# A change to a kernel

A Trainium2 kernel in Tile. Each change is traced through the code before it is run; then its result is given, and at the end why.

## The inputs

From the reference program:

~~~python
D_MODEL = 1024
BATCH = 1
SEQ = 1024
DEPTH = 2
GRID_W = 64
CTX_LEN = 256
N_MIXERS = 2
EPS = 1e-6
RET_HEADS = 4
RET_DK = 256
RET_DV = 512
RET_QK = RET_HEADS * RET_DK
RET_V = RET_HEADS * RET_DV
RET_IN = 2 * RET_QK + 2 * RET_V
RET_CHUNK = 128
ROPE_BASE = 10000.0
LRU_WIDTH = 1280
LRU_BLOCKS = 10
LRU_BW = LRU_WIDTH // LRU_BLOCKS
CONV_W = 4
LRU_C = 8.0
N_RET = (DEPTH + 1) // 2
N_LRU = DEPTH // 2
kernel_name = "hybrid_retention_rglru_prefix_dit"
_drawn_inputs = setup_inputs
def setup_inputs(seed: int = 0) -> dict:
    key = jax.random.key(seed)
    ks = jax.random.split(key, 24)
    f32 = jnp.float32
    nrm = lambda k, shape, s: jax.random.normal(k, shape, f32) * s
    x = nrm(ks[0], (BATCH, SEQ, D_MODEL), 1.0)
    c = nrm(ks[1], (BATCH, D_MODEL), 1.0)
    ctx = nrm(ks[2], (BATCH, CTX_LEN, D_MODEL), 1.0)
    c_ctx = nrm(ks[3], (D_MODEL,), 1.0)
    mod_w = nrm(ks[4], (DEPTH, D_MODEL, 3 * D_MODEL), D_MODEL ** -0.5)
    mod_b = nrm(ks[5], (DEPTH, 3 * D_MODEL), 0.02)
    norm_pre = 1.0 + nrm(ks[6], (DEPTH, D_MODEL), 0.02)
    norm_post = 1.0 + nrm(ks[7], (DEPTH, D_MODEL), 0.02)
    ret_w_in = nrm(ks[8], (N_RET, D_MODEL, RET_IN), D_MODEL ** -0.5)
    base = jnp.log1p(-(2.0 ** (-5.0 - jnp.arange(RET_HEADS, dtype=f32))))
    ret_log_decay = base * (1.0 + nrm(ks[9], (N_RET, 2, RET_HEADS), 0.1))
    ret_gn = 1.0 + nrm(ks[10], (N_RET, RET_V), 0.02)
    ret_w_out = nrm(ks[11], (N_RET, RET_V, D_MODEL), RET_V ** -0.5)
    lru_w_in = nrm(ks[12], (N_LRU, D_MODEL, 2 * LRU_WIDTH), D_MODEL ** -0.5)
    lru_conv_w = nrm(ks[13], (N_LRU, CONV_W, LRU_WIDTH), CONV_W ** -0.5)
    lru_conv_b = nrm(ks[14], (N_LRU, LRU_WIDTH), 0.01)
    lru_w_a = nrm(ks[15], (N_LRU, 2, LRU_BLOCKS, LRU_BW, LRU_BW), LRU_BW ** -0.5)
    lru_b_a = nrm(ks[16], (N_LRU, 2, LRU_WIDTH), 0.01)
    lru_w_x = nrm(ks[17], (N_LRU, 2, LRU_BLOCKS, LRU_BW, LRU_BW), LRU_BW ** -0.5)
    lru_b_x = nrm(ks[18], (N_LRU, 2, LRU_WIDTH), 0.01)
    a_pow_c = jax.random.uniform(ks[19], (N_LRU, 2, LRU_WIDTH), f32, 0.9, 0.999)
    a_base = a_pow_c ** (1.0 / LRU_C)
    lru_lambda = jnp.log(a_base) - jnp.log1p(-a_base)
    lru_w_out = nrm(ks[20], (N_LRU, LRU_WIDTH, D_MODEL), LRU_WIDTH ** -0.5)
    return {"x": x, "c": c, "ctx": ctx, "c_ctx": c_ctx,
            "mod_w": mod_w, "mod_b": mod_b, "norm_pre": norm_pre, "norm_post": norm_post,
            "ret_w_in": ret_w_in, "ret_log_decay": ret_log_decay, "ret_gn": ret_gn, "ret_w_out": ret_w_out,
            "lru_w_in": lru_w_in, "lru_conv_w": lru_conv_w, "lru_conv_b": lru_conv_b,
            "lru_w_a": lru_w_a, "lru_b_a": lru_b_a, "lru_w_x": lru_w_x, "lru_b_x": lru_b_x,
            "lru_lambda": lru_lambda, "lru_w_out": lru_w_out}
def setup_inputs(seed=0):
    import zlib
    import numpy as np
    out = dict(_drawn_inputs(seed))
    spreads = {}
    factors = {'norm_pre': 2.705,
     'norm_post': 4.145,
     'ret_gn': 15.896,
     'lru_conv_b': 5.751,
     'lru_b_a': 64.0,
     'lru_b_x': 46.96}
    for name, (base, spread) in spreads.items():
        noise = np.random.default_rng([zlib.crc32(name.encode()), seed]).standard_normal(out[name].shape)
        drawn = base * np.exp(spread * noise) if base else spread * noise
        out[name] = __import__('jax').numpy.asarray(drawn.astype(out[name].dtype))
    for name, factor in factors.items():
        out[name] = (out[name] * factor).astype(out[name].dtype)
    return out
~~~

## The kernel

This version passes the check below. Parts that the changes do not touch are left out, as marked.

~~~python
from contextlib import ExitStack
import numpy as np
import concourse.bass as bass
import concourse.tile as tile
from concourse import mybir
from concourse._compat import with_exitstack
F = mybir.dt.float32
R = mybir.dt.float32r
BF = mybir.dt.bfloat16
AF = mybir.ActivationFunctionType
ALU = mybir.AluOpType
PSUM = bass.MemoryType.PSUM
DRAM = bass.MemoryType.DRAM
P = 128
D = 1024
KT = D // P
SEQ = 1024
# ... lines 18 to 23 left out
NB = 10
# ... lines 25 to 50 left out
def hybrid_kernel(ctx: ExitStack, tc: tile.TileContext, x, cx, cst, rope, par, ldec,
                  mod0, modw, wru, wro, wlx, wlg, wgt, wlo, out):
    nc = tc.nc
    V, A, G, T, S = nc.vector, nc.scalar, nc.gpsimd, nc.tensor, nc.sync
    def pool(name, stack=ctx, space=None, side="left"):
# ... lines 56 to 73 left out
    dog = dp.tile([P, 8, NB - 2, P], F, name="dog")
# ... lines 75 to 107 left out
        def at(self, i, g, k, n=1):
# ... lines 109 to 124 left out
    def w1_split(u, w, lo=0, hi=D, on=G, hi_on=A):
# ... lines 126 to 147 left out
    def pbank(name, bufs=6):
# ... lines 149 to 180 left out
    def modulated(xts, g, bank, alloc, on_y=None):
        for k in range(KT):
# ... lines 183 to 185 left out
            modulate(ps, y, g, k, on_y if on_y and k % 2 else V, V if k % 2 else G)
# ... lines 187 to 199 left out
    def mod_mul(acc, mw):
        for kt in range(KT):
            o, a = acc[:, kt % 2, :], act[:, kt, 0:1]
# ... lines 203 to 206 left out
        V.tensor_tensor(acc[:, 0, :], acc[:, 0, :], acc[:, 1, :], ALU.add)
    def mod_cols(ps, acc):
        for s_ in range(2):
            T.matmul(ps[:, 2 * s_:2 * s_ + 2], acc[:, 0, s_ * P:(s_ + 1) * P], ones[:, 0:2], start=True, stop=True)
# ... lines 211 to 220 left out
    def mod_step(k):
        accl[k] = sp_y().rearrange("p (a b) -> p a b", a=2)
        mod_mul(accl[k], mws.pop(k))
    def mod_close(k):
        ps = psa.tile([P, 512], F, tag=("kt", "md")[bool(k)], name="ps_c")
        mod_cols(ps, accl.pop(k))
        mod_done(k, ps[:, 0:1], ps[:, 2:3])
    def modulate0(k):
        t = xT[k // 4][:, k % 4, :]
        modulate(t, t, 0, k, A, V if k == 7 else G)
# ... lines 231 to 249 left out
    warm = psa.tile([P, 512], F, tag="md", name="warm")
    for i in range(WARM):
        if i == WARM // 2:
            ps0 = psa.tile([P, 512], F, tag="kt", name="ps_c")
            mod_cols(ps0, accl.pop(0))
# ... lines 255 to 283 left out
    split_a(4, on=V)
# ... lines 285 to 328 left out
    start_order.close()
# ... lines 330 to 335 left out
    def g_piece(pool_, h, u, g, w, tag, bufs, put=S.dma_start):
# ... lines 337 to 343 left out
    def finish_g(pool_, h, u, g, ps, tag, bufs, put=S.dma_start):
# ... lines 345 to 356 left out
    with ExitStack() as st:
        ep = None
        def mod_mul1(acc, mw, k, w):
            if k == 0:
                V.tensor_scalar(acc, mw, act[:, k, w:w + 1], None, ALU.mult)
            else:
                V.scalar_tensor_tensor(acc, mw, act[:, k, w:w + 1], acc, ALU.mult, ALU.add)
        def mod_vec(layer, kind, vecs):
            accs = [ep.tile([P, D], F, tag=f"acc{w}", name="acc") for w in vecs]
            for k in range(KT):
                mw = ep.tile([P, D], F, tag="mwl", name="mwl", bufs=2)
                S.dma_start(mw, modw[layer, k * P:(k + 1) * P, kind * D:(kind + 1) * D])
                for w, acc in zip(vecs, accs):
                    mod_mul1(acc, mw, k, w)
            return accs
        def mod_sum(layer, kind, vecs, accs, lo=0, n=D, then=None):
            m, k0 = n // P, lo // P
            ps = psa.tile([P, 512], F, tag="md", name="ps_m")
            ps = ps[:, 0:4 * m].rearrange("p (w b c) -> p w b c", w=2, c=2)
            for w, acc in enumerate(accs):
                for k in range(m):
                    T.matmul(ps[:, w, k], acc[:, k * P:(k + 1) * P], ones[:, 0:2], start=True, stop=True)
            if then:
                then(lambda: mod_cols_done(layer, kind, vecs, ps, m, k0))
            else:
                mod_cols_done(layer, kind, vecs, ps, m, k0)
# ... lines 383 to 394 left out
        def decays():
            ct = ep.tile([P, 3, 2 * C], F, name="ct")
            S.dma_start(ct, cst[:, C_RELF:C_POS].rearrange("p (a b) -> p a b", a=3))
            pos = ep.tile([P, 9], F, name="pos")
            S.dma_start(pos, cst[:, C_POS:C_END])
            lg = ep.tile([P, 2 * H], F, name="lg")
            S.dma_start(lg, ldec.partition_broadcast(P))
            V.scalar_tensor_tensor(lg, lg, -1.0, lg, ALU.mult, ALU.min)
            for h in range(H):
                lf, lb = lg[:, h:h + 1], lg[:, H + h:H + h + 1]
                m = ep.tile([P, 2 * C], F, tag="m", name="m", bufs=2)
# ... lines 406 to 408 left out
                G.tensor_tensor(m, m, ct[:, 2], ALU.add)
# ... lines 410 to 414 left out
        def rates():
            sm_ = ep.tile([P, 4, 2 * NB], F, name="spl")
# ... lines 417 to 443 left out
        def finish_kq(h, g, kq, pse):
# ... lines 445 to 457 left out
            G.tensor_tensor(o2[:, 0], r[0, 0], r[1, 1], ALU.subtract)
            G.tensor_tensor(o2[:, 1], r[1, 0], r[0, 1], ALU.add)
# ... lines 460 to 472 left out
        def v_stage(h, chunks, between=None):
            un = [w1_unit(h, 4 + u) for u in range(4)]
            for c in chunks:
# ... lines 476 to 478 left out
                ev = ep.tile([P, 2, DV], F, tag="ev", name="ev", bufs=2)
# ... lines 480 to 507 left out
        st0.close()
        ep = pool("evB", st, side="right")
        accs = [mod_vec(0, 0, (1,))]
        def next_mod():
            mod_sum(0, 0, (1,), accs.pop())
            accs.append(mod_vec(0, 1, (1,)))
# ... lines 514 to 516 left out
        def ep_s(dt=F, n=512):
            return ep.tile([P, n], dt, tag="sgu", name="y", bufs=3)
# ... lines 519 to 521 left out
        g_unit(ep, 0, 2, (0, 1))
        squares(xts, lambda: ep.tile([P, D], BF, tag="sgu", name="junk", bufs=3), rstd0[:, 8:10], range(2))
        norm_x(xts, rstd0[:, 8:10])
        mod_sum(0, 1, (1,), accs.pop())
        st.pop_all().close()
        evA_st.close()
        ep = pool("evS", st, side="right")
        def rr(name="rr", dt=F):
            return ep.tile([P, 512], dt, tag="rr", name=name, bufs=8)
        def cb(shape, dt=R, name="cb"):
            return ep.tile(shape, dt, tag="cb", name=name, bufs=6)
        raws_ = [0]
        def raw_w(h, u):
# ... lines 535 to 537 left out
            else:
                raw = ep.tile([P, D], F, tag="rw", name="raw", bufs=2)
            S.dma_start(raw, wru[h, u])
            return raw
        def store(n, dst, src):
            later(n, lambda: S.dma_start(dst, src))
        def unit_cb(h, u):
            raw, wh, wl = raw_w(h, u), cb([P, D]), cb([P, D])
            w1_split(u, (raw, wh, wl), on=(V, V, G)[u % 3])
# ... lines 547 to 560 left out
        def ctx_done(h, kind, u, ps, scale=1.0):
            o = rr("ctx").rearrange("p (a b) -> p a b", a=2)
# ... lines 563 to 565 left out
            else:
                A.activation(o, ps, AF.Copy, scale=scale)
                store(1, (dk if kind == "k" else dq)[h][0], o)
                if kind == "k":
                    later(4, lambda: keys(h, 0, (o[:, 0], o[:, 1])))
        waiting = []
        def later(n, fn):
            waiting.append([n, fn])
# ... lines 574 to 580 left out
        g_piece(ep, 0, 3, 0, w, "rr", 8)
        hT.alloc(2)
        modulated(xts, 2, pbank, rr)
        g_piece(ep, 0, 3, 1, w, "rr", 8)
# ... lines 585 to 588 left out
        for nm in ("T2", "T1", "T3", "T4"):
            prods[nm] = [big([P, 4, 512], R, nm) if nm == "T4" else
                         ep.tile([P, 4, 512], R, name=nm) if nm == "T3" and i else
                         wp.tile([P, 4, 512], R, tag="tw", name=nm, bufs=5) for i in range(2)]
        def sums(k):
# ... lines 594 to 597 left out
            G.tensor_tensor(y12, y22, y12, ALU.subtract)
            V.tensor_tensor(y22, y22, y11, ALU.subtract)
            G.tensor_tensor(y21, y21, y22, ALU.subtract)
            for nm, y, on in (("T2", y22, V), ("T1", y11, V), ("T3", y12, V), ("T4", y21, G)):
# ... lines 602 to 632 left out
        class Seven:
            ORDER = ("A11", "A12", "S2", "S1", "S3", "S4", "A22", "A21")
            LO = {"A11": 1, "A12": 1, "S2": 1, "S1": 1, "S3": 1, "S4": 1, "A22": 1, "A21": 1}
# ... lines 636 to 644 left out
            def prep(self, nm):
                on = (V, G)[self.LO[nm]]
                if self.v:
                    hi, lo = cb([P, D]), cb([P, D])
                else:
                    both = cb([P, 2, 512])
                    hi, lo = both[:, 0], both[:, 1]
                self.w[nm] = hi, lo
                for n in range(0, 512 * self.slots, 512):
                    a1, a2, b1, b2 = ([q[:, n:n + 512] for q in self.q] + [None] * 3)[:4]
                    src = {"A11": a1, "A12": a2, "A21": b1, "A22": b2}.get(nm)
                    if src is None:
                        if nm == "S4":
                            src = self.s2.pop(0)
                            V.tensor_tensor(src, a2, src, ALU.subtract)
                        else:
                            src = ep.tile([P, 512], F, tag="s", name="s", bufs=4)
                            if nm == "S3":
                                V.tensor_tensor(src, a1, b1, ALU.subtract)
                            else:
                                V.tensor_tensor(src, b1, b2, ALU.add)
                            if nm == "S2":
                                V.tensor_tensor(src, src, a1, ALU.subtract)
                                self.s2.append(src)
                    h_, l_ = hi[:, n:n + 512], lo[:, n:n + 512]
                    A.activation(h_, src, AF.Copy)
                    split_l(on, l_, src, h_)
            def banks(self, nm):
                return [pbank(nm) for _ in range(self.slots)]
            def mm(self, pss, nm, bt, first=True):
                w, x = self.w[nm], prods[bt]
                for b, ps in enumerate(pss):
                    for j in range(self.slots):
                        for k in range(4):
                            for i, (w_, x_) in enumerate(((0, 0), (0, 1), (1, 0))):
                                flags = dict(start=first and j == 0 and k == 0 and i == 0, stop=k == 3 and i == 2,
                                             skip_group_check=True)
                                if self.v:
                                    o = (2 * b + j) * P
                                    T.matmul(ps[:, j * C:(j + 1) * C], x[x_][:, k, o:o + P],
                                             w[w_][:, k * C:(k + 1) * C], **flags)
                                else:
                                    T.matmul(ps, w[w_][:, k * P:(k + 1) * P], x[x_][:, k, :], **flags)
            def ctx(self, e):
                ws = [self.w[nm] for nm in (("A11", "A12"), ("A21", "A22"))[e]]
                if self.v or e == 0:
                    self.px = pbank("ps_x").rearrange("p (a b) -> p a b", a=2)
                for j in range(self.slots):
                    for k in range(KT):
                        w, kk = ws[k // 4], k % 4
                        for i, (w_, x_) in enumerate(((0, 0), (0, 1), (1, 0))):
                            flags = dict(start=k == 0 and i == 0, stop=k == KT - 1 and i == 2)
                            if self.v:
                                T.matmul(self.px[:, j], hT.seg(x_, 2, k, j * P, P), w[w_][:, kk * C:(kk + 1) * C],
                                         **flags)
                            else:
                                T.matmul(self.px[:, e], w[w_][:, kk * P:(kk + 1) * P], hT.at(x_, 2, k)[:, 0, :],
                                         **flags)
                if self.v:
                    o = rr("ev").rearrange("p (a b) -> p a b", a=2)
                    A.activation(o, self.px, AF.Copy)
                    store(1, dv[self.h][0][:, :, e * C:(e + 1) * C], o)
                elif e:
                    ctx_done(self.h, self.kind, self.u - 8 if self.kind == "g" else self.u, self.px, self.scale)
            def keep(self, pss):
                out = []
                for ps in pss:
                    out.append(rr("keep"))
                    A.activation(out[-1], ps, AF.Copy, scale=self.scale)
                return out
            def plus(self, pss, kept):
                for ps, t in zip(pss, kept):
                    if self.scale == 1.0:
                        V.tensor_tensor(t, ps, t, ALU.add)
                    else:
                        V.scalar_tensor_tensor(t, ps, self.scale, t, ALU.mult, ALU.add)
                return kept
            def use(self, nm):
                if nm == "A11":
                    self.pa = self.banks("pa")
                    self.mm(self.pa, nm, "B11")
                    self.r1 = self.keep(self.pa)
                elif nm == "A12":
# ... lines 728 to 734 stand in the diff
                elif nm == "S1":
# ... lines 736 to 741 stand in the diff
                elif nm == "S4":
                    self.mm(self.pc, nm, "B22", False)
                    self.done(0, 1, self.plus(self.pc, self.u2))
                elif nm == "A22":
                    self.mm(self.pa, nm, "T4", False)
                    self.done(1, 0, self.pa)
                else:
                    self.ctx(1)
            def done(self, i, g, ts):
                h, raw = self.h, (i, g) == (1, 0)
                if self.kind == "v":
                    for b, t in enumerate(ts):
                        if raw:
                            t, ps = rr("ev"), t
                            A.activation(t, ps, AF.Copy)
                        store(1, dv[h][1 + 2 * g + b][:, :, i * C:(i + 1) * C], t.rearrange("p (a b) -> p a b", a=2))
                elif self.kind == "g":
                    o = rr("sgu") if raw else ts[0]
                    A.activation(o, ts[0], AF.Silu)
                    for j in range(2):
                        store(1, dg[h][1 + 2 * g + j][:, self.u - 8 + i, :], o[:, j * C:(j + 1) * C])
                else:
                    self.c[i, g] = ts[0]
                    if (0, g) in self.c and (1, g) in self.c:
                        self.rotate(g, self.c[0, g], self.c[1, g])
            def rotate(self, g, ce, co):
                dst = (dk if self.kind == "k" else dq)[self.h]
                cos, sin = (cs[:, t, g * 512:(g + 1) * 512] for t in range(2))
                t0, t1 = rr("rot"), rr("rot")
                c2 = co if g else rr("rot")
                s = 1.0 if g else self.scale
                V.tensor_tensor(t0, ce, cos, ALU.mult)
                V.scalar_tensor_tensor(t1, co, s, sin, ALU.mult, ALU.mult)
                V.tensor_tensor(ce, ce, sin, ALU.mult)
                V.scalar_tensor_tensor(c2, co, s, cos, ALU.mult, ALU.mult)
                G.tensor_tensor(t0, t0, t1, ALU.subtract)
                G.tensor_tensor(ce, ce, c2, ALU.add)
                for j in range(2):
                    for e, o in enumerate((t0, ce)):
                        store(2, dst[1 + 2 * g + j][:, e, :], o[:, j * C:(j + 1) * C])
                if self.kind == "k":
                    for j in range(2):
                        later(5 + j, lambda j=j: keys(self.h, 1 + 2 * g + j, [o[:, j * C:(j + 1) * C] for o in (t0, ce)]))
        work = [Seven(h, kind, u) for h in range(1, H) for kind, u in
                (("k", 0), ("q", 2), ("v", 4), ("g", 8), ("g", 10))[:3 if h == H - 1 else 5]]
        steps = [(w, nm) for w in work for nm in Seven.ORDER]
        MP = 256
        mods = [(l, kind, vecs, lo, MP) for l, kind, vecs in ((0, 2, (0, 1)), (1, 0, (0, 1)), (1, 1, (0, 1)), (1, 2, (0,)))
                for lo in range(0, D, MP)]
        mod_steps = [(m, k) for m in mods for k in range(KT + 1)]
        mod_raw = {}
        accs = {}
        def mod_load(i):
            (l, kind, vecs, lo, n), k = mod_steps[i]
            if k < KT:
                mod_raw[i] = ep.tile([P, n], F, tag="mwl", name="mwl", bufs=3)
                A.dma_start(mod_raw[i], modw[l, k * P:(k + 1) * P, kind * D + lo:kind * D + lo + n])
        def mod_do(i):
# ... lines 800 to 814 stand in the diff
        seven_order.enter_context(tc.manual_schedule())
        made, room, raws_free = 0, 6, 4
        held = []
        loads = [(w, i) for w in work for i in range(4 if w.v else 2)]
        def load_raws():
            nonlocal raws_free
            while loads and raws_free:
                w, i = loads.pop(0)
                w.load(i)
                raws_free -= 1
        def preps():
            nonlocal made, room, raws_free
            while made < len(steps):
                nw, nn = steps[made]
                need = {"A11": 1, "A12": 2}.get(nn, 4) if nw.v else 4
                if nw.slots > room or len(nw.q) < need:
                    break
                nw.prep(nn)
                room -= nw.slots
                made += 1
                if nn == "A21":
                    raws_free += 4 if nw.v else 2
            load_raws()
        load_raws()
        preps()
        for si, (w, nm) in enumerate(steps):
            if made <= si:
                preps()
            w.use(nm)
            if si == len(steps) - 4:
                gate0 = w1_unit(3, 8)
            if si == len(steps) - 2:
                for i in range(2):
                    t = big([P, 4, 512], R, "hT10")
                    S.dma_start(t.bitcast(F), dh[i])
# ... lines 850 to 865 stand in the diff
                        mod_load(mod_i + 2)
            assert si + 1 < len(steps) or mod_i == len(mod_steps)
        while waiting:
            tick()
    epa_st.close()
    p3 = ExitStack()
    p2 = ExitStack()
    b2p = pool("big2", p3, side="right")
    ra = pool("retA", p2, side="right")
    def big2(shape, dt, name):
        return b2p.tile(shape, dt, tag="big2", name=name, bufs=2)
    def raw2(name, src):
        raw = ra.tile([P, 2, C], F, tag="raw2", name=name, bufs=3)
        S.dma_start(raw, src)
        return raw
    def raw4(name):
        return ra.tile([P, D], F, tag="raw4", name=name, bufs=2)
    def raw_v(h, c):
        raw = raw4("vraw").rearrange("p (a b) -> p a b", a=2)
        S.dma_start(raw, dv[h][c])
        return raw
    def load_v(h, c, raw=None, on=None):
        raw = raw_v(h, c) if raw is None else raw
        vh = ra.tile([P, 2, DV], R, tag="vh", name="vh", bufs=2)
        vl = ra.tile([P, 2, DV], R, tag="vl", name="vl", bufs=2)
        A.activation(vh, raw, AF.Copy)
        split_l(on or G, vl, raw, vh)
        return vh, vl
    def split_qk(pool_, raw, nm, bufs, on=None):
        qh = pool_.tile([P, 2, C], R, tag=nm + "h", name=nm + "h", bufs=bufs)
        ql = pool_.tile([P, 2, C], R, tag=nm + "l", name=nm + "l", bufs=bufs)
        A.activation(qh, raw, AF.Copy)
        split_l(on or G, ql, raw, qh)
        return qh, ql
    def load_q(h, c, raw=None, on=None):
        return split_qk(ra, raw2("qraw", dq[h][c]) if raw is None else raw, "q", 2, on)
    def load_kd(h, d, c, raw=None):
        if raw is None:
            raw = raw2("ktraw", dkt[h][c])
        kd = (ra if d else rc).tile([P, 2, 2, DK], R, tag="kd", name="kd")
        kh, kl = kd[:, 0], kd[:, 1]
        for tt in range(2):
            A.activation(kh[:, tt], raw[:, tt], AF.Copy, scale=kdec(h, d, tt))
            V.scalar_tensor_tensor(kl[:, tt], raw[:, tt], kdec(h, d, tt), kh[:, tt].bitcast(F),
                                   ALU.mult, ALU.subtract)
        return kh, kl
    opart, stB, stF, spB, spF = {}, {}, {}, {}, {}
    def state_half(bank, h, d, st_, e, kk, vv):
        ps = bank("g")
        n = 0
        for tt in range(2):
            for a, b in ((0, 0), (0, 1), (1, 0)):
                T.matmul(ps, kk[a][:, tt, e * P:(e + 1) * P], vv[b][:, tt, :], start=n == 0, stop=n == 5)
                n += 1
        if st_["new"]:
            V.tensor_copy(st_["t"][:, e, :], ps)
        else:
            V.scalar_tensor_tensor(st_["t"][:, e, :], st_["t"][:, e, :], cd[:, h, d:d + 1], ps, ALU.mult, ALU.add)
    def state_of(table, h):
        if h not in table:
            table[h] = {"t": big2([P, 2, DV], F, "stB") if table is stB else rc.tile([P, 2, DV], F, name="stF"),
                        "new": True}
        else:
            table[h]["new"] = False
        return table[h]
    def state_both(d):
        both = big2([P, 2, 2, DV], R, "sB") if d else first_sf.pop() if first_sf else new_sf()
        return both[:, 0], both[:, 1]
    def new_sf():
        return rc.tile([P, 2, 2, DV], R, name="sF")
    first_sf = []
    def state_split(state, d):
        sh, sl = state_both(d)
        A.activation(sh, state, AF.Copy)
        split_l(V, sl, state, sh)
        return sh, sl
    def q_state(bank, qq, ss_, qt):
        ps = bank("qs")
        n = 0
        for e in range(2):
# ... lines 946 to 957 left out
    def back_step(bank, h, i):
        c = BC[i]
        if c:
            qq = bq.pop((h, i))
# ... lines 962 to 966 left out
        if c != 1:
            kk, vv = bkv.pop((h, i))
# ... lines 969 to 995 left out
    def fwd_load(h, c, raws=(None, None)):
# ... lines 997 to 1004 left out
        on = V if (h, c) == (0, 0) else G
# ... lines 1006 to 1030 left out
    psa_st.close()
    p1.close()
# ... lines 1033 to 1060 left out
    def out_proj(s, qt, later=False):
# ... lines 1062 to 1077 left out
        if later:
# ... lines 1079 to 1081 left out
    class Finish:
# ... lines 1083 to 1102 left out
        def gate(self):
# ... lines 1104 to 1106 left out
            G.tensor_tensor(self.y, self.y, self.xt, ALU.add)
        def store(self):
            if self.t >= 2:
                G.dma_start(dx1[self.t - 2], self.y)
# ... lines 1111 to 1115 left out
    def convert(c, xn, ks=range(0, KT, 2), lo_on=(V, G), bank=bank_a, later=False):
# ... lines 1117 to 1141 left out
        if later:
# ... lines 1143 to 1178 left out
    def within(s, qt):
# ... lines 1180 to 1186 left out
        if s.c:
            op = opart.pop((s.h, s.c, qt))
# ... lines 1189 to 1258 left out
    seven_order.close()
    for si, (h, c) in enumerate(seq[1:-5], 1):
# ... lines 1261 to 1268 left out
        if si > 1:
# ... lines 1270 to 1294 left out
        cur = fwd_load(*seq[si + 1])
# ... lines 1296 to 1312 left out
    for c in range(5):
# ... lines 1314 to 1320 left out
        pieces = [lambda k=k: convert(c - 3, xnl[c - 3], (k,), (G, G)) for k in range(0, KT, 2)] if c > 2 else []
        def piece():
            if pieces:
                pieces.pop(0)()
# ... lines 1325 to 1423 left out
    p2l.close()
# ... lines 1425 to 1427 left out
    def unit(src, tag, w=D, bufs=3, dst=None, on=G, raw=None):
# ... lines 1429 to 1462 left out
    split = convert(2, xnl[2], bank=bank_m, later=True)
# ... lines 1464 to 1484 left out
    p2s.close()
# ... lines 1486 to 1503 left out
    split = convert(3, xnl[3], (4, 6), later=True)
# ... lines 1505 to 1512 left out
    last_order.close()
    p2.close()
# ... lines 1515 to 1519 left out
    def stage_x(b, done=(), both=None):
        xrp = xrps[b % 2]
        for g in (2, 0, 1):
            if g not in done:
                project_x(b, g)
        xc = wt("xc")
        def cw(j):
            return prm[:, V_CW + 4 * b + j:V_CW + 4 * b + j + 1]
        for o, i, n in ((SEQ, SEQ + GAP, CTX), (0, 0, SEQ)):
            V.tensor_scalar(xc[:, o:o + n], xrp[:, i + 2:i + 2 + n], cw(2), prm[:, V_CB + b:V_CB + b + 1],
                            ALU.mult, ALU.add)
            for j in (0, 1, 3):
                V.scalar_tensor_tensor(xc[:, o:o + n], xrp[:, i + j:i + j + n], cw(j), xc[:, o:o + n],
                                       ALU.mult, ALU.add)
        xh, xl = both or [lp.tile([P, NTOK], R, tag=f"xc{i}", name=f"xc{i}") for i in "hl"]
        def split():
            A.activation(xh, xc, AF.Copy)
            split_l(V, xl, xc, xh)
        if both:
            return xc, (xh, xl), split
        split()
        return xc, (xh, xl)
    def stage_g(b):
        w = unit(wlg[b], "wx") if b else wlg0
        gs = lp.tile([P, SEQ], F, tag="gs", name="gs", bufs=3)
        for g in range(2):
            ps = proj(w, g) if b or g else psg0[:, 0:512]
            o = gs[:, g * 512:(g + 1) * 512]
            A.activation(o, ps, AF.Sigmoid)
            V.tensor_tensor(o, ps, o, ALU.mult)
        return gs
    def gate(b, q, wg, xx, alloc=wt):
        pg = bank_g()
        for g in range(3):
            for i, (w_, x_) in enumerate(((0, 0), (0, 1), (1, 0))):
                T.matmul(pg[:, GO[g]:GO[g] + GN[g]], wg[w_][:, q * P:(q + 1) * P],
                         xx[x_][:, GO[g]:GO[g] + GN[g]], start=i == 0, stop=i == 2)
        d, isx = divmod(q, 2)
        bcol = (V_BX if isx else V_BA) + d * NB + b
        s = alloc(f"gate{q}")
        A.activation(s, pg[:, 0:NTOK], AF.Sigmoid, bias=prm[:, bcol:bcol + 1])
        return s
    def decay(b, gates, allocs=(wt, wt), between=None):
        ats = []
        for d in range(2):
            r = gates[2 * d]
            at = allocs[d]("a")
            col = d * NB + b
            A.activation(at, r, AF.Exp, scale=spc[:, 1, col:col + 1])
            A.activation(r, r, AF.Tanh, scale=spc[:, 0, col:col + 1])
            ats.append(at)
            if d == 0 and between:
                between()
        return ats
    def weigh(d, ats, gates):
        r, qd = gates[2 * d], wt("qd")
        G.tensor_tensor(qd, ats[d], ats[d], ALU.mult)
        V.scalar_tensor_tensor(r, qd, 1.0, r, ALU.add, ALU.mult)
    def stage_r1(b, xc, xx):
        wg = wgs.pop(b)
        gates = [gate(b, q, wg, xx) for q in range(4)]
        ats = decay(b, gates)
        for d in range(2):
            weigh(d, ats, gates)
            G.tensor_tensor(gates[2 * d + 1], gates[2 * d + 1], xc, ALU.mult)
        return ats, gates
    def stage_r2(b, ats, gates, gs, on=G):
        for d in range(2):
            A.activation(gates[2 * d], gates[2 * d], AF.Sqrt)
        hs = []
        for d in range(2):
            at, qd, hh = ats[d], gates[2 * d], gates[2 * d + 1]
            V.tensor_tensor(qd, qd, hh, ALU.mult)
            def dr(a, lo, hi):
                return a[:, lo:hi][:, ::-1] if d else a[:, lo:hi]
            V.tensor_tensor_scan(dr(hh, SEQ, NTOK), dr(at, SEQ, NTOK), dr(qd, SEQ, NTOK), 0.0, ALU.mult, ALU.add)
            last = hh[:, SEQ:SEQ + 1] if d else hh[:, NTOK - 1:NTOK]
            V.tensor_tensor_scan(dr(hh, 0, SEQ), dr(at, 0, SEQ), dr(qd, 0, SEQ), last, ALU.mult, ALU.add)
            hs.append(hh)
        hsum = hs[0][:, 0:SEQ]
# ... lines 1600 to 1606 stand in the diff
    load_wg(0)
    for b in range(NB - 1):
        x_[b] = stage_x(b, (2, 0) if b < 2 else ())
        if b >= 2:
            stage_r2(b - 2, *r_.pop(b - 2), g_[b - 2])
            store_g(b - 2, g_.pop(b - 2))
        g_[b] = stage_g(b)
        if b:
            r_[b - 1] = stage_r1(b - 1, *x_.pop(b - 1))
            load_wg(b)
    wl_ = {}
    def raw_op():
        return op_.tile([P, D], F, tag="raw", name="raw", bufs=2)
    def load_wl(k, hi=A, lo=V, raw=None):
        w = big([P, 2, D], R, "wl")
        raw = raw_op() if raw is None else raw
        S.dma_start(raw, wlo[k * P:(k + 1) * P, :])
        wl_[k] = w
        return lambda: split_wl(w, raw, hi, lo)
    def split_wl(w, raw, hi, lo):
        if hi is A:
            A.activation(w[:, 0, :], raw, AF.Copy)
        else:
            hi.tensor_copy(w[:, 0, :], raw)
        split_l(lo, w[:, 1, :], raw, w[:, 0, :])
    ogs = {}
    def load_og(t, lo=V):
        n = NB - 2
        both = big2([P, 2, n, P], R, "ogA")
        og = op_.tile([P, n, P], F, tag="ograw", name="og")
        S.dma_start(og, dog[:, t])
        A.activation(both[:, 0], og, AF.Copy)
        split_l(lo, both[:, 1], og, both[:, 0])
        for k in range(n):
            ogs[t, k] = both[:, 0, k, :], both[:, 1, k, :]
    def split_g(b, gs):
        both = [op_.tile([P, SEQ], R, tag="og89", name="og89", bufs=4) for _ in range(2)]
        A.activation(both[0], gs, AF.Copy)
        split_l(V, both[1], gs, both[0])
        for t in range(8):
            ogs[t, b] = tuple(o[:, t * P:(t + 1) * P] for o in both)
    def mm4(py, t, k, ns=range(2)):
        for i, (o_, w_) in enumerate(((0, 0), (0, 1), (1, 0))):
            for n in ns:
                T.matmul(py[n], ogs[t, k][o_], wl_[k][:, w_, n * 512:(n + 1) * 512],
                         start=k == 0 and i == 0, stop=k == NB - 1 and i == 2)
    fp = None
    def finish(t, py, step=D):
        xr = fp.tile([P, D], F, tag="xr", name="xr", bufs=2)
        S.dma_start(xr, dx1[t])
        ss = fp.tile([P, 2], F, tag="ss", name="ss", bufs=2)
        z = fp.tile([P, D], F, tag="z", name="z", bufs=2)
        for n in range(2):
            junk = fp.tile([P, 512], BF, tag="junk", name="junk", bufs=2)
            A.activation(junk, py[n], AF.Square, accum_out=ss[:, n:n + 1])
            V.tensor_tensor(z[:, n * 512:(n + 1) * 512], py[n], gn1[:, n * 512:(n + 1) * 512], ALU.mult)
        V.tensor_tensor(ss[:, 0:1], ss[:, 0:1], ss[:, 1:2], ALU.add)
        rms_rstd(ss[:, 0:1])
        for lo in range(0, D, step):
            hi = lo + step
            V.scalar_tensor_tensor(z[:, lo:hi], z[:, lo:hi], ss[:, 0:1], xr[:, lo:hi], ALU.mult, ALU.add)
            S.dma_start(out[0, t * P:(t + 1) * P, lo:hi], z[:, lo:hi])
    def bank_p():
        py = py4.tile([P, 2, 512], F, tag="py", name="py", bufs=3)
        return [py[:, n, :] for n in range(2)]
    xw9 = [big([P, NTOK + 4 * P], R, "xw9") for _ in range(2)]
    xc9, xx9, split9 = stage_x(NB - 1, (), [t[:, :NTOK] for t in xw9])
    stage_r2(NB - 3, *r_.pop(NB - 3), g_[NB - 3])
    store_g(NB - 3, g_.pop(NB - 3))
    gs9 = stage_g(NB - 1)
    tail = ExitStack()
    tail.enter_context(tc.manual_schedule())
    py_st = ExitStack()
    wg, (xc8, xx) = wgs.pop(NB - 2), x_.pop(NB - 2)
    raws = [big([P, 2, D], F, "raws") for _ in range(2)]
    wst_b = [load_wl(0, A, V, raws[0][:, 0])]
    raw9 = wraws.tile([P, 4 * P], F, tag="raw", name="raw", bufs=2)
    S.dma_start(raw9, wgt[NB - 1])
    wst_b += [load_wl(k, V if k == 1 else A, V, raws[k // 2][:, k % 2]) for k in range(1, 4)]
    w9 = [t[:, NTOK:] for t in xw9]
# ... lines 1687 to 1691 left out
    G.tensor_tensor(gates8[1], gates8[1], xc8, ALU.mult)
# ... lines 1693 to 1695 left out
    G.tensor_tensor(gates8[3], gates8[3], xc8, ALU.mult)
    wst.close()
# ... lines 1698 to 1709 left out
    G.tensor_tensor(gates9[1], gates9[1], xc9, ALU.mult)
# ... lines 1711 to 1715 left out
    G.tensor_tensor(gates9[3], gates9[3], xc9, ALU.mult)
    for k in range(4, K1):
        wst_b[k]()
    px_st.close()
# ... lines 1720 to 1727 left out
    load_wl(K1, lo=G)()
# ... lines 1729 to 1731 left out
    for t in range(1, 4):
# ... lines 1733 to 1735 left out
        if t == 1:
            for d in range(2):
                weigh(d, ats9, gates9)
            load_og(3, G)
# ... lines 1740 to 1744 left out
    lst.close()
    for k in range(K1, NB):
        for t in range(4):
            mm4(pys[t], t, k)
    tail.close()
    fp = pool("fin", p3, side="right")
    gn1 = fp.tile([P, D], F, name="gn1")
    S.dma_start(gn1, dgn[2].rearrange("o d -> (o d)").partition_broadcast(P))
    for t in range(4):
        finish(t, pys[t])
    for t in range(4, 8):
        load_og(t)
        py = bank_p() if t in (5, 6) else [bank_a("py") for _ in range(2)]
        last = t == 7
        for ns in ((0,), (1,)) if last else (range(2),):
            for k in range(NB):
                mm4(py, t, k, ns)
        finish(t, py, 512 if last else D)
    py_st.close()
    pa_st.close()
    p3.close()
def _tables():
    cst = np.zeros((P, C_END), np.float32)
    cst[:, C_EYE:C_EYE + P] = np.eye(P)
    cst[:, C_ONE:C_ONE + P] = 1.0
    p = np.arange(P)
    i = np.arange(C)
    for a in range(2):
        rel = i[None, :] - (a * P + p)[:, None]
        cst[:, C_RELF + a * C:C_RELF + (a + 1) * C] = np.maximum(rel, 0)
        cst[:, C_RELB + a * C:C_RELB + (a + 1) * C] = np.maximum(-rel, 0)
        cst[:, C_EYE2 + a * C:C_EYE2 + (a + 1) * C] = rel == 0
        n = a * P + p
        cst[:, C_POS + a] = C - 1 - n
        cst[:, C_POS + 2 + a] = n + 1
        cst[:, C_POS + 4 + a] = n
        cst[:, C_POS + 6 + a] = C - n
    cst[:, C_POS + 8] = C
    grid_w = 64
    n_freq = DK // 4
    inv = np.float32(10000.0) ** (-np.arange(n_freq, dtype=np.float32) / np.float32(n_freq))
    row = np.repeat(np.arange(SEQ // grid_w, dtype=np.float32), grid_w)
    col = np.tile(np.arange(grid_w, dtype=np.float32), SEQ // grid_w)
    ang = np.concatenate([row[:, None] * inv, col[:, None] * inv], axis=-1).astype(np.float32)
    rope = np.stack([np.cos(ang.astype(np.float64)).T, np.sin(ang.astype(np.float64)).T], axis=1)
    return cst, np.ascontiguousarray(rope.astype(np.float32))
def _cols(v):
    return np.asarray(v).reshape(-1, P).T
def kernel(**inputs):
    import concourse.bacc as bacc
    from concourse.bass_utils import run_bass_kernel_spmd as run
    a = {k: np.asarray(v) for k, v in inputs.items()}
    cst, rope = _tables()
    mb = a["mod_b"].reshape(2, 3, D)
    par = np.concatenate([
        np.stack([_cols(a["c"][0]), _cols(a["c_ctx"])], axis=2).reshape(P, 2 * KT),
        _cols(a["norm_pre"]), _cols(mb[:, 0]), _cols(mb[:, 1]), _cols(mb[:, 2]), _cols(a["norm_post"]), _cols(a["ret_gn"][0]),
        a["lru_conv_w"][0].reshape(4, NB, P).transpose(2, 1, 0).reshape(P, 4 * NB),
        _cols(a["lru_conv_b"][0]), _cols(a["lru_b_a"][0]), _cols(a["lru_b_x"][0]), _cols(a["lru_lambda"][0]),
    ], axis=1)
    w = a["ret_w_in"][0].reshape(KT, P, -1)
    units = []
    for h in range(H):
        for off in (H * DK, 0):
            cols = w[:, :, off + h * DK:off + (h + 1) * DK]
            units += [cols[:, :, e::2].transpose(1, 0, 2).reshape(P, D) for e in range(2)]
        off = 2 * H * DK + h * DV
        cols = w[:, :, off:off + DV]
        if h == 0:
            units += list(cols.reshape(4, 2, P, DV).transpose(0, 2, 1, 3).reshape(4, P, D))
        else:
            units += list(cols.reshape(2, 4, P, 2, C).transpose(3, 0, 2, 1, 4).reshape(4, P, D))
        off += H * DV
        units += [w[:, :, off + u * P:off + (u + 1) * P].transpose(1, 0, 2).reshape(P, D) for u in range(4)]
    wru = np.stack(units).reshape(H, 12, P, D)
    mod0 = a["mod_w"][0][:, :2 * D].reshape(KT, P, 2, KT, P).transpose(3, 1, 0, 2, 4).reshape(KT, P, KT, 2 * P)
    wl = a["lru_w_in"][0].reshape(KT, P, 2, NB, P).transpose(2, 3, 1, 0, 4).reshape(2, NB, P, D)
    wa, wx = a["lru_w_a"][0], a["lru_w_x"][0]
    wgt = np.stack([wa[0], wx[0], wa[1], wx[1]], axis=2).reshape(NB, P, 4 * P)
    arrays = {
        "x": a["x"][0], "ctx": a["ctx"][0], "cst": cst, "rope": rope, "par": par,
# ... lines 1826 to 1832 stand in the diff
        ins[f"in_{name}"] = v
        args.append(nc.dram_tensor(f"in_{name}", v.shape, mybir.dt.from_np(v.dtype), kind="ExternalInput").ap())
    args.append(nc.dram_tensor("out_0", (1, SEQ, D), F, kind="ExternalOutput").ap())
    with tile.TileContext(nc) as tc:
        hybrid_kernel(tc, *args)
    r = run(nc, [ins], core_ids=[0])
    return r.results[0]["out_0"]
~~~

## The check

Each version is built for the chip and then run in the instruction-level simulator with its race detector on. The run must end, and the outputs must be finite and agree with the reference within bounds. A version can fail by a data race, a semaphore race, a deadlock, NaN or inf, wrong values, a read of memory that it has not written, or a refusal by the build. The simulator fills memory that was never written with NaN and refuses most reads of bytes that still belong to an earlier tile. Tile gives a tile its slot at its first write; tiles of one tag take their slots in the order in which the code first writes them, while other ready work may be reordered; a deadlock over slots is found when the kernel is built.

## Change 1, to the kernel above

~~~diff
--- before.py
+++ after.py
@@ -728,7 +728,8 @@
                     pb = self.banks("pb")
                     self.mm(pb, nm, "B21")
                     self.done(0, 0, self.plus(pb, self.r1))
-                    self.ctx(0)
+                    if self.v:
+                        self.ctx(0)
                 elif nm == "S2":
                     self.mm(self.pa, nm, "T2", False)
                     self.u2 = self.keep(self.pa)
@@ -736,6 +737,8 @@
                     self.pc = self.banks("pc")
                     self.mm(self.pc, nm, "T1")
                     self.r5 = self.keep(self.pc)
+                    if not self.v:
+                        self.ctx(0)
                 elif nm == "S3":
                     self.mm(self.pa, nm, "T3", False)
                     self.done(1, 1, self.plus(self.pa, self.r5))
@@ -800,15 +803,15 @@
             m, k = mod_steps[i]
             if k == KT:
                 a_ = accs.pop(m)
-                mod_sum(*m[:3], a_, *m[3:], lambda fn: later(2, fn))
+                later(MGAP, lambda: mod_sum(*m[:3], a_, *m[3:], lambda fn: later(2, fn)))
                 return
             if k == 0:
-                accs[m] = [ep.tile([P, m[4]], F, tag=f"acc{w}", name="acc", bufs=1) for w in m[2]]
+                accs[m] = [ep.tile([P, m[4]], F, tag=f"acc{w}", name="acc", bufs=2) for w in m[2]]
             mw = mod_raw.pop(i)
             for w, acc in zip(m[2], accs[m]):
                 mod_mul1(acc, mw, k, w)
-        mod_i = mod_at = 0
-        MGAP = 1
+        mod_i = 0
+        MGAP = 5
         for i in range(3):
             mod_load(i)
         seven_order = ExitStack()
@@ -850,16 +853,13 @@
                     hT.t[1, 0, i] = t
                 gate1 = w1_load(3, 9)
             held.append(w.slots)
-            if nm not in ("A11", "A22"):
+            if nm not in ("A11", "A22") and (w.v or nm not in ("A12", "S2")):
                 room += sum(held)
                 held = []
             preps()
             tick()
             for i in range({"v": 3, "g": 2}.get(w.kind, int(nm in ("A11", "A12", "S2", "S1", "A21")))):
                 if mod_i < len(mod_steps):
-                    if mod_steps[mod_i][1] == KT and si < mod_at + MGAP:
-                        break
-                    mod_at = si
                     mod_do(mod_i)
                     mod_i += 1
                     if mod_i + 2 < len(mod_steps):
@@ -1600,7 +1600,8 @@
         V.tensor_tensor(hsum, hsum, hs[1][:, 0:SEQ], ALU.add)
         on.tensor_tensor(gs, gs, hsum, ALU.mult)
     def store_g(b, gs):
-        G.dma_start(dog[:, :, b, :], gs.rearrange("p (t c) -> p t c", c=P))
+        for t in (0, 4):
+            G.dma_start(dog[:, t:t + 4, b, :], gs[:, t * P:(t + 4) * P].rearrange("p (t c) -> p t c", c=P))
     x_, r_, g_, wgs = {}, {}, {}, {}
     def load_wg(b, on=G):
         wgs[b] = unit(wgt[b], "wg", 4 * P, 1, lp, on)
@@ -1826,7 +1827,7 @@
         "ldec": a["ret_log_decay"][0].reshape(-1), "mod0": mod0, "modw": a["mod_w"], "wru": wru, "wro": a["ret_w_out"][0],
         "wlx": wl[0], "wlg": wl[1], "wgt": wgt, "wlo": a["lru_w_out"][0],
     }
-    nc = bacc.Bacc("TRN2", target_bir_lowering=False, num_devices=1)
+    nc = bacc.Bacc("TRN2", target_bir_lowering=False, num_devices=1, dynamic_dma_scratch_size=8192)
     ins, args = {}, []
     for name, v in arrays.items():
         v = np.ascontiguousarray(v)
~~~

### Trace

1. Hunks in diff order.
 - `use`, A12: `self.ctx(0)` runs there only for v. It touches the `ps_x` bank and the A11/A12 weights.
 - `use`, S1: non-v runs `ctx(0)` after `keep(self.pc)`.
 - `mod_do`: `mod_sum` becomes a callback through `later(MGAP, ...)`. Tags `acc0`/`acc1` go from one buffer to two. `mod_at` goes and `MGAP` becomes 5.
 - Main loop: non-v returns no room after A12 or S2. The guard that broke out before a closing step is gone.
 - `store_g`: one DMA becomes two of four column blocks.
 - `Bacc`: the DMA scratch is set to 8192.

2. Does the late `ctx(0)` still find its weights? `prep` takes one `cb` slot per non-v step and `room` starts at 6. With A11..S4 prepped, six are out. A11, A12 and S2 only append to `held`. S1 appends a fourth and `room += sum(held)` returns four, after `w.use(nm)` has traced `ctx(0)`. Then A22, A21 and the next A11, A12 can be prepped. The S1 weight is fourth of six, so it is always made in time. Going q to v: S1 returns 4, spent on A22, A21 and v.A11 (2); S3 and S4 return 1 each for v.A12; A21 returns 2 with A22's. The count never starves.

3. PSUM for the move. Non-v holds `pa`, `pc` and `px` from S1, and `pb` is read by V in A12. That is at most four of the six `pbank` buffers. In `px`, group e=0 is complete before `start` of e=1 clears the bank's bits, and the Trainium skill (PSUM page) says that clearing leaves data. `self.px` is set by `e == 0` before A21 reads it. This place is sound.

4. Names in the deferred sum. `m` and `a_` are locals of each `mod_do` call, so the lambda keeps its own pair. `mod_sum(*m[:3], a_, *m[3:], ...)` binds layer, kind, vecs, accs, lo, n, then. The final `while waiting: tick()` drains it. The body of `tick` is left out; it is called once a step, before the mod loop.

5. `store_g`: source `gs[:, t*P:(t+4)*P]` is [128,512] viewed as [128,4,128]; destination is `dog[:, t:t+4, b, :]`, the same shape. t=0 and t=4 cover 0..7 once. Scratch is halved, as is each of these transfers. Legal as printed.

6. How many accumulators are live? Each mod takes nine steps, k=0..8; the close of mod a is index 9a+8, and the k==0 of mod a+2 is index 9a+18. Steps per use are one at five of the eight k and q uses, three for v, two for g. For h=1, k runs 0..4, q 5..9, and v use u runs 10+3u..12+3u.
 - Mod 0 closes at 8, in q's S1. Five ticks later is v u=0. Mod 2 starts at 18 in u=2, so this one fits.
 - Mod 1 closes at 17 in v u=2 (16, 17, 18). Its sum is traced five ticks later, about u=7.
 - Mod 2 fills 18..26 and closes in u=5.
 - Mod 3 starts at 27, also in u=5 (25, 26, 27).
 At index 27 mods 1 and 2 both await their matmuls, and a third `acc0` is first written with `bufs=2`. The removed lines `if mod_steps[mod_i][1] == KT and si < mod_at + MGAP: break` no longer hold anything back, and nothing bounds the distance of ten mod steps against five ticks.

7. Can the sum overtake that write? The region is under `tc.manual_schedule()`. If the printed order governs slots, V's first write of mod 3 needs a release by matmuls traced two uses later. That cannot be met at the build. If only each engine's own order binds, PE may run on past V: at u=5 the weights of A22 and A21 are prepped, A22 needs `pa` already read by V in S3, and `ctx(1)` needs one free bank. PE then reaches mod 1's sum. So this first trip is not by itself a cycle in the looser reading.

8. The same on h=2, in the looser reading. v use u runs 76+3u..78+3u.
 - Mod 8 closes at 80 in u=1; sum at u=6; `mod_cols_done`, two ticks on, at about u=8, the next unit's first use.
 - Mod 9 closes at 89 in u=4; sum at about u=9.
 - Mod 11 starts at 99 in u=7 (97, 98, 99), with mods 9 and 10 holding both slots.
 V stops at u=7 until PE does mod 9's sum. That sum allocates `tag="md"`, which mod 8's columns hold until `mod_cols_done` reads them at u=8. The reader must be V or A, since the Trainium skill (PSUM page) bars GpSimd. V is stopped. A is stopped too: `mod_load(102)` is `A.dma_start` into the slot of step 99's `mwl` (three buffers), which V has not read. If `md` has one buffer, PE waits on V or A and V waits on PE. The buffer count of `md` and the exact tick rule are left out; six `pbank` buffers plus `kt` and `md` would already fill eight banks if they share the space.

9. Remaining places. The mod 9 and 10 windows in g at two steps a use need five uses for ten steps, so the tick comes first and those fit. Extra SBUF is 1 KiB each for `acc0` and `acc1`, against scratch being cut; the whole total cannot be formed.

10. Weighing. The moved context products, the room count, the split store and the names hold on the printed lines. The third accumulator against two buffers at mod index 27 is plain arithmetic, with the slot's release traced later than the write that needs it; on the looser order the `md` bank closes a cycle at index 99 if it has one buffer. The forecast is a deadlock over slots, found at the build; the doubt left is how freely the manual schedule lets the matmuls run ahead.

Verdict before the run: it deadlocks (chance of passing: 35 in 100).

### Result

The version deadlocked.

~~~text
DeadlockException: Deadlock detected!
Tile ps_m_4995 (needed by I-4996, InstMatmult from kernel.py::378) is waiting for a slot of tag 'md' of pool 'ps1' (bufs=1); all of that tag's slots are held by ps_m_4852.
Tile acc_4947 (needed by I-4949, InstTensorScalarPtr from kernel.py::361) is waiting for a slot of tag 'acc0' of pool 'evS' (bufs=2); all of that tag's slots are held by acc_4504, acc_4724.
Tile mwl_4951 (needed by I-4952, InstDMACopy from kernel.py::801) is waiting for a slot of tag 'mwl' (without tag= or offset=, a tile's tag is its name) of pool 'evS' (bufs=3); all of that tag's slots are held by mwl_4867, mwl_4943, mwl_4945.
If the tiles on a line above must be live at the same time, raise bufs= for their tag or give some of them another tag.
  line 1837, in kernel: with tile.TileContext(nc) as tc:
~~~

## Trying a fix

Steps 6 and 8 found it: `acc_4947`, likely mod 11, lacks a slot while `acc_4504` and `acc_4724` await sums; `ps_m_4995` lacks `md` (bufs=1), held by `ps_m_4852`. `mwl_4951` stalls behind V. A third accumulator buffer keeps the five-tick delay; shortening `MGAP` would undo it.

~~~diff
--- before.py
+++ after.py
@@ -807,5 +807,5 @@
                 return
             if k == 0:
-                accs[m] = [ep.tile([P, m[4]], F, tag=f"acc{w}", name="acc", bufs=2) for w in m[2]]
+                accs[m] = [ep.tile([P, m[4]], F, tag=f"acc{w}", name="acc", bufs=3) for w in m[2]]
             mw = mod_raw.pop(i)
             for w, acc in zip(m[2], accs[m]):
~~~

At three mod steps a use, mod a+3 starts 19 steps after mod a closes, six or seven uses later; the sum comes after five ticks, so its release is traced first. Sums are at least three uses apart and `md` is likely read after two ticks. The patch adds 2 KiB per partition, 4 KiB with the change, against 8 KiB likely freed from a 16 KiB scratch. A fault behind this one, such as the smaller scratch itself, remains the main doubt. Chance of passing: 80 in 100.

The patched version passed the check.

The run confirms that three accumulator buffers remove the deadlock with the five-tick delay kept; it was not run on a chip, and no run tested the other hunks alone. The patch cures the fault for 2 KiB more per partition and gives up no part of the change. The try's `md` timing rests on the left-out `tick` and `mod_cols_done`; that the scratch argument counts bytes per partition is not printed.

## Why change 1 failed

A tile's first write waits while other tiles hold every slot of its tag; the message reports this wait for `acc0`, `md` and `mwl`. When the last reader of every one of these slots is queued behind that very write, or is held up by a wait for another slot whose reader is, none of them can ever be freed. Before the change, `mod_sum` was called inline at the close, ahead of the next `k == 0`, so `bufs=1` sufficed for the accumulators.

On a chip. The build stops while the instructions are being ordered, so no program exists and nothing reaches a chip.

The trace in hindsight. Step 8 decided it: index 99, `acc0` full, `md` held until a reader queued, likely, behind V, `mwl` blocking the other queue. The message bears out the held slots and settles the doubt about `md`: one buffer.

Step 9 is false in "The mod 9 and 10 windows in g". Mod 9 closes at 89 in v u=4 and mod 11 starts at 99 in u=7, so that window is wholly in v, and it is step 8's own failing case; mod 10's window, 98 to 108, is the one that fits.

Step 10 names index 27 first, and its count there holds; the message's chain points, likely, to 99, which step 10 also names for the looser order.

Step 8 rested on the left-out `tick` and bank count.

To carry over. When a change defers the reader that frees a pooled tile, count how many such tiles the writer can start before that reader is issued, over the fastest stretch of the loop, and follow every other pooled tile the reader itself needs, to see whether the wait for its slot leads back to the writer.
